# A change to a kernel

A Trainium2 kernel in Tile. Each change is traced through the code before it is run; then its result is given, and at the end why.

## The inputs

From the reference program:

~~~python
D_MODEL = 1024
BATCH = 1
SEQ = 1024
DEPTH = 2
DEC_BATCH = 1
DEC_SEQ = 32
PAST_LEN = 128
CHUNK = 64
N_META = 16
Q_BLOCK = 128
SCAN_BLOCK = 64
EPS = 1e-6
L2_EPS = 1e-6
GROUP_W = D_MODEL // 4
MIX_W = 4 * GROUP_W
A_HEADS = 4
A_NOPE = 64
A_ROPE = 32
A_V = GROUP_W // A_HEADS
A_QRANK = 192
A_KVRANK = 128
A_SCALE = (A_NOPE + A_ROPE) ** -0.5
ROPE_BASE = 10000.0
B_HEADS = 4
B_HD = GROUP_W // B_HEADS
B_W_LORA = 64
B_A_LORA = 64
B_G_LORA = 128
B_GN_EPS = 64e-5
C_HEADS = 4
C_P = GROUP_W // C_HEADS
C_GROUPS = 2
C_N = 64
C_CONV = 4
C_CONV_CH = GROUP_W + 2 * C_GROUPS * C_N
D_HEADS = 4
D_DK = GROUP_W // D_HEADS
D_DV = GROUP_W // D_HEADS
D_CONV = 4
D_CONV_CH = 3 * GROUP_W
D_FF = 2816
FFN_CONV = 3
A_COLS = A_QRANK + A_KVRANK + A_ROPE
B_COLS = 3 * GROUP_W + B_W_LORA + B_A_LORA + B_G_LORA
C_COLS = GROUP_W + C_CONV_CH + C_HEADS
D_COLS = D_CONV_CH + GROUP_W + 2 * D_HEADS
IN_COLS = A_COLS + B_COLS + C_COLS + D_COLS
_first_inputs = setup_inputs
~~~

The reference program's inputs, by name, type and shape:

~~~text
x_prompt: float32 [1, 1024, 1024]
x_sample: float32 [1, 32, 1024]
cache_mla_ckv: float32 [2, 1, 128, 128]
cache_mla_krope: float32 [2, 1, 128, 32]
state_rwkv: float32 [2, 1, 4, 64, 64]
state_rwkv_shift: float32 [2, 1, 1024]
state_ssd: float32 [2, 1, 4, 64, 64]
state_ssd_conv: float32 [2, 1, 3, 512]
state_gdn: float32 [2, 1, 4, 64, 64]
state_gdn_conv: float32 [2, 1, 3, 768]
state_ffn_conv: float32 [2, 1, 2, 5632]
meta_tokens: float32 [16, 1024]
norm1_g: float32 [2, 1024]
w_in: float32 [2, 1024, 3180]
a_gq: float32 [2, 192]
a_wuq: float32 [2, 192, 384]
a_gkv: float32 [2, 128]
a_wuk: float32 [2, 128, 256]
a_wuv: float32 [2, 128, 256]
a_gout: float32 [2, 256]
b_mu: float32 [2, 1024]
b_w0: float32 [2, 256]
b_w2: float32 [2, 64, 256]
b_a0: float32 [2, 256]
b_a2: float32 [2, 64, 256]
b_g2: float32 [2, 128, 256]
b_kk: float32 [2, 256]
b_ka: float32 [2, 256]
b_rk: float32 [2, 4, 64]
b_gnw: float32 [2, 256]
b_gnb: float32 [2, 256]
c_convw: float32 [2, 4, 512]
c_convb: float32 [2, 512]
c_dtb: float32 [2, 4]
c_alog: float32 [2, 4]
c_d: float32 [2, 4]
c_gnorm: float32 [2, 256]
d_convw: float32 [2, 4, 768]
d_alog: float32 [2, 4]
d_dtb: float32 [2, 4]
d_gnorm: float32 [2, 64]
w_out: float32 [2, 1024, 1024]
norm2_g: float32 [2, 1024]
f_wup: float32 [2, 1024, 5632]
f_convw: float32 [2, 3, 5632]
f_wdown: float32 [2, 2816, 1024]
final_g: float32 [1024]
~~~

## The kernel

This version passes the check below. Parts that the changes do not touch are left out, as marked.

~~~python
import math
import numpy as np
import concourse.bass as bass
import concourse.tile as tile
from concourse import mybir
F32 = mybir.dt.float32
F32R = mybir.dt.float32r
AF = mybir.ActivationFunctionType
ALU = mybir.AluOpType
AX = mybir.AxisListType
PSUM = bass.MemoryType.PSUM
DRAM = bass.MemoryType.DRAM
# ... lines 13 to 23 left out
TH = HS + NPR
XBLK = [(0, 308), (308, 384), (692, 384)]
HBLK = [(0, 320), (320, 384), (704, 384)]
NBLK = 3
BATCH = [(0, 0, 3), (0, 3, 2), (1, 5, 3), (1, 8, 3), (2, 11, 3), (2, 14, 3)]
NSLOT = 17
DFF = 2816
NFF = 22
FG = [(2 * i, 2) for i in range(NFF // 2)]
NF = 5
TI = 800
RB = 0.4
RC = 3.0
RA = 1.0
# ... lines 38 to 43 stand in the diff
KH = 4
EPS = 1e-6
A_SCALE = 96 ** -0.5
DEC = math.exp(-0.5)
BIG = 2.0 ** 62
NEG = -1e30
SIDES = ("right", "left")
B_ORDER = [f"b{i}" for i in (6, 7, 0, 1, 2, 3, 4, 5)]
FIRST = B_ORDER[:NF]
_A, _B, _C, _D = 0, 352, 1376, 2148
CPERM = [64 * (2 * g + a) + d for a in range(2) for g in range(2) for d in range(64)]
def _win_cols():
    r = lambda a, n: list(range(a, a + n))
# ... lines 57 to 74 left out
WIN_IDX = {n: i for i, n in enumerate(WIN_ORDER)}
# ... lines 76 to 78 left out
for _n, _k in (("g1", 8), ("g2", 8), ("mu", 8), ("w0", 2), ("a0", 2), ("kk", 2), ("ka", 2), ("rk", 2), ("gnw", 2),
# ... lines 80 to 93 left out
for _n, _k in (("ones", 128), ("cst", 8), ("ident", 128), ("blk", 128), ("mb", 256), ("mk", 256), ("mm", 128), ("sneg", 64),
# ... lines 95 to 98 left out
def _consts():
    c = np.zeros((P, NC0), np.float32)
    def put(n, a):
        o, k = _C0[n]
        a = np.asarray(a, np.float32).reshape(a.shape[0], -1)
        assert a.shape[1] == k, (n, a.shape, k)
        c[:a.shape[0], o:o + k] = a
    put("ident", np.eye(128))
# ... lines 107 to 144 left out
    cs = np.zeros((128, 8))
    cs[:] = [1.0, EPS, 64e-5, math.log(0.125), 0, 0, 0, 0]
    put("cst", cs)
    return c
def _rope_tables():
    half = 16
    inv = np.power(np.float32(10000.0), -np.arange(half, dtype=np.float32) / np.float32(half)).astype(np.float32)
    pos = np.zeros(TH, np.float32)
    pos[:NS] = 128 + np.arange(NS)
    pos[HS:] = np.arange(NPR) - NM
    ang = (pos[None, :] * inv[:, None]).astype(np.float32)
    cos, sin = np.cos(ang), np.sin(ang)
    c32 = np.concatenate([cos, cos], 0)
    s32 = np.concatenate([-sin, sin], 0)
    return np.stack([np.tile(c32, (4, 1)), np.tile(s32, (4, 1))], 1).astype(np.float32)
MPB = dict(u=11, U=5, v=2, i=4, w=9, w1=2, w2=1, w4=1, w5=1, xc=2, a0=1, ld=1, k=4, st=3)
MPD = dict(u=14, U=4, v=3, i=5, w=4, w1=2, w2=1, w4=1, w5=1, xc=2, ld=1, k=4, st=3)
# ... lines 162 to 168 stand in the diff
class Net:
    def __init__(self, nc, tc, io):
# ... lines 171 to 176 stand in the diff
        return f"{s}_{self.n}"
    def cc(self, n, lo=0, k=None, p0=0, p1=P):
        o, kk = _C0[n]
        k = kk - lo if k is None else k
        return self.const[p0:p1, o + lo:o + lo + k]
    def vec(self, n, i, p0=0, p1=P):
        o, k = _V[n]
        return self.vecs[p0:p1, o + i:o + i + 1]
    def vecr(self, n):
        o, k = _V[n]
        return self.vecs[:, o:o + k]
    def wv(self, n, i, p0=0, p1=P):
        o, k = _W[n]
        return self.drv[p0:p1, o + i:o + i + 1]
    def wvr(self, n):
        o, k = _W[n]
        return self.drv[:, o:o + k]
    def one(self, p0=0, p1=P):
        return self.cc("cst", 0, 1, p0, p1)
# ... lines 196 to 202 stand in the diff
        self.nc.vector.tensor_tensor(out, a, b, op=ALU.mult)
    def stt(self, out, a, s, b, op0, op1):
        self.nc.vector.scalar_tensor_tensor(out, a, s, b, op0=op0, op1=op1)
    def ts(self, out, a, s1, s2=None, op0=ALU.mult, op1=None):
        if s2 is None:
            self.nc.vector.tensor_scalar(out, a, s1, None, op0=op0)
        else:
            self.nc.vector.tensor_scalar(out, a, s1, s2, op0=op0, op1=op1)
    def cp(self, out, in_):
        self.nc.vector.tensor_copy(out, in_)
    def acp(self, out, in_):
        self.nc.scalar.copy(out, in_)
    def dma(self, out, in_):
        self.nc.sync.dma_start(out=out, in_=in_)
    def rsqrt(self, out, in_, scale, eps, tmp):
        p0, p1 = 0, out.shape[0]
        self.act(tmp, in_, AF.Ln, scale=scale, bias=self.cc("cst", eps, 1, p0, p1))
        self.act(out, tmp, AF.Exp, scale=-0.5)
    def sigmoid_from_exp(self, out, e):
        self.ts(e, e, BIG, 1.0, ALU.min, ALU.add)
# ... lines 223 to 230 left out
    def load_w(self, src, n=1024, act_hi=True, pool=None):
# ... lines 232 to 238 left out
        self.dma(raw[:, :n] if len(src.shape) == 2 else raw.rearrange("p (m c) -> p m c", m=src.shape[1]), src)
        self.split(hi[:, :n], lo[:, :n], raw[:, :n], act_hi)
        return hi, lo
    def dense(self, ps, w, xs, c0, n, off=0, first=True, last=True):
        hi, lo = w
        nk = len(xs)
        for k, (xh, xl) in enumerate(xs):
            a, b = off + k * P, off + (k + 1) * P
            self.mm(ps, hi[:, a:b], xh[:, c0:c0 + n], start=first and k == 0, stop=False)
# ... lines 248 to 251 left out
    def mean_sq(self, xt, n, late=False):
        t = lambda tag: self.sp.tile([P, 384], F32, tag=tag, name=self.nm(tag))
        ps = self.pp.tile([P, 512], F32, tag="g", name=self.nm("nps"))
        accs = [t("na") for _ in range(2)]
        if late:
            for k in range(KD):
                sq = t("nt")
                self.act(sq[:, :n], xt[k], AF.Square)
                self.mm(ps[:, :n], self.cc("ones"), sq[:, :n], k == 0, k == KD - 1)
        else:
            for e in range(2):
                acc = accs[e]
                self.act(acc[:, :n], xt[4 * e], AF.Square)
                for k in range(4 * e + 1, 4 * e + 4):
                    sq = t("nt")
                    self.act(sq[:, :n], xt[k], AF.Square)
                    (self.nc.vector, self.nc.gpsimd)[e].tensor_tensor(acc[:, :n], acc[:, :n], sq[:, :n], op=ALU.add)
            self.tt(accs[0][:, :n], accs[0][:, :n], accs[1][:, :n], ALU.add)
            self.mm(ps[:, :n], self.cc("ones"), accs[0][:, :n])
# ... lines 271 to 273 left out
    def norm(self, xt, b, hs):
        n = XBLK[b][1]
        r = self.mean_sq(xt, n)
        for k in range(KD):
            t = self.sp.tile([P, 384], F32, tag="nt", name=self.nm("nt"))
            self.stt(t[:, :n], xt[k], self.vec("g1", k), r[:, :n], ALU.mult, ALU.mult)
# ... lines 280 to 288 left out
    def norm2(self, xt, b):
        n = XBLK[b][1]
        r = self.mean_sq(xt, n, b == 2)
        def scale(k):
            t = xt[k] if b else self.sp.tile([P, 384], F32, tag="nt", name=self.nm("nt"))[:, :n]
            self.stt(t, xt[k], self.vec("g2", k), r[:, :n], ALU.mult, ALU.mult)
# ... lines 295 to 302 left out
    def w_in_tile(self, l, nme, hs, done, pool=None):
        with self.tc.high_priority(HPO):
            w = self.load_w(self.io["win"][l, WIN_IDX[nme]], pool=pool)
        def block(b):
# ... lines 307 to 309 left out
            with self.tc.high_priority(HPO):
                done(nme, b, n, ps)
        return block
    def raw_tile(self, nme, b, n, ps, hist, h):
# ... lines 314 to 319 left out
        self.acp(rt[:, 3:3 + n], ps[:, :n])
# ... lines 321 to 327 left out
    def done_b(self, nme, b, n, ps):
# ... lines 329 to 332 left out
        self.stt(o[:, :n], rt[:, 2:2 + n], self.vec("mu", i), o[:, :n], ALU.mult, ALU.add)
# ... lines 334 to 342 left out
    def done_conv(self, nme, b, n, ps, i, hist, cw, bias, ocv, dst):
# ... lines 344 to 350 left out
        for w in (2, 1, 0):
            self.stt(t[:, :n], rt[:, w:w + n], self.vec(cw, 4 * i + w), t[:, :n], ALU.mult, ALU.add)
# ... lines 353 to 376 left out
    def done_a(self, nme, b, n, ps):
# ... lines 378 to 381 left out
        self.acp(t[0:r, :n], ps[0:r, :n])
        if i == 2:
            self.cp(self.sm[96:108, c0:c0 + n], ps[96:108, :n])
            self.smalls(b)
        self.dma(self.ain[b][0:r, i, :n], t[0:r, :n])
    def smalls(self, b):
# ... lines 388 to 399 left out
        self.stt(sp, q(tmp, 0), 0.0, sp, ALU.max, ALU.add)
        self.ts(q(tmp, 2), sp, self.wv("nal", 0, 0, 12))
        for bi, (blk, s0, ns) in enumerate(BATCH):
            if blk == b:
                w = 64 * ns
                cs = slice(64 * s0 - c0, 64 * s0 - c0 + w)
                self.nc.vector.tensor_tensor_scan(cum[:, cs], self.cc("scan", 0 if bi == 0 else 64, w, 64, 76),
                                                  q(tmp, 2)[:, cs], 0.0, op0=ALU.mult, op1=ALU.add)
# ... lines 408 to 410 left out
        for src, sel, c, k in ((self.sm[64:76], (64, 76), 0, 4), (self.sm[0:12], (0, 12), 4, 2)):
            ps = self.pp.tile([P, 512], F32, tag="e", name=self.nm("colp"))
            pv = ps[:, :ns * k].rearrange("p (s c) -> p s c", c=k)
            for half in range(2):
                for s in range(ns):
                    self.mm(pv[64 * half:64 * half + 64, s], src[:, 64 * (s0 + s):64 * (s0 + s) + 64],
                            self.cc("selc", 6 * half + c, k, *sel))
            self.cp(self.cols[:, s0:s0 + ns, c:c + k], pv)
    def attn_setup(self, l):
        t = lambda tag, shape, a: a.tile(shape, F32, tag=tag, name=self.nm(tag))
        q = self.aq
        self.wukv = t("wukv", [P, 512], q)
        self.dma(self.wukv, self.io["wukv"][l])
        cckv = t("cckv", [P, 128], q)
        self.dma(cckv, self.io["cckv"][l])
        ckr = t("ckr", [P, 128], q)
        self.dma(ckr[64:96], self.io["ckr"][l])
        self.wuq0 = t("wuq0", [P, 512], q)
        self.wuq1 = t("wuq1", [P, 512], q)
        self.dma(self.wuq0, self.io["wuq"][l, 0:128])
        self.dma(self.wuq1[0:64], self.io["wuq"][l, 128:192])
# ... lines 432 to 437 left out
        self.cp(self.K[64:96, :, NPR:NPR + 128], ckr[64:96].unsqueeze(1).to_broadcast([32, 4, 128]))
        self.k_nope(cckv, 0, 128, NPR)
        self.v_tile(cckv[:, 0:128], 9)
    def k_nope(self, src, s0, n, dst):
        for p in range(2):
            ps = self.pp.tile([P, 512], F32, tag="g", name=self.nm("kps"))
            self.mm(ps[:, :n], self.wukv[:, 128 * p:128 * p + 128], src[:, s0:s0 + n])
            self.acp(self.K[0:64, 2 * p, dst:dst + n], ps[0:64, :n])
            self.acp(self.K[0:64, 2 * p + 1, dst:dst + n], ps[64:128, :n])
    def v_tile(self, src, i, n=P):
        ps = self.pp.tile([P, 512], F32, tag="g", name=self.nm("vps"))
        self.mm(ps[0:n, :256], src, self.wukv[:, 256:512])
        self.acp(self.V[0:n, i].rearrange("p r (b d) -> p r b d", b=3)[:, :, 0:3:2, :],
                 ps[0:n, :256].rearrange("p (r b d) -> p r b d", r=2, b=2))
    def attn_prep(self, l, b):
        c0, n = HBLK[b]
        t = lambda tag, shape=(P, 384): self.aq.tile(list(shape), F32, tag=tag, name=self.nm(tag))
# ... lines 455 to 460 left out
        self.dma(rope[:, :, :n], self.io["rope"][:, :, c0:c0 + n])
# ... lines 462 to 464 left out
        ps = pg()
        self.mm(ps[:, :n], self.cc("ones"), sq[:, :n])
        r = t("at")
        self.rsqrt(r[:, :n], ps[:, :n], 1.0 / 128, 1, sq[:, :n])
        self.stt(cn[:, :n], cn[:, :n], self.vec("gkv", 0), r[:, :n], ALU.mult, ALU.mult)
        self.dma(self.io["o_ckv"][l][:, c0:c0 + n], cn[:, :n])
        ps = pg()
        self.mm(ps[64:96, :n], self.cc("perm", 0, 32, 64, 96), mix[64:96, :n])
# ... lines 473 to 476 left out
        self.tt(kr[64:96, :n], kr[64:96, :n], kr2[64:96, :n], ALU.add)
        self.dma(self.io["o_kr"][l][:, c0:c0 + n], kr[64:96, :n])
        yield
        for a0, a1, dst in [(0, NS, NPR + 128), (HS, n, 0)] if b == 0 else [(0, n, c0 - HS)]:
            m = a1 - a0
            self.nc.gpsimd.tensor_copy(self.K[64:96, :, dst:dst + m],
                                       kr[64:96, a0:a1].unsqueeze(1).to_broadcast([32, 4, m]))
            self.k_nope(cn, a0, m, dst)
        if b == 0:
            self.v_tile(cn[:, 0:NS], 10, NS)
            ps = pg()
            for h in range(4):
                H, v = slice(32 * h, 32 * h + 32), slice(64 * h, 64 * h + 64)
                self.mm(ps[H, :256], cn[:, NS:64], self.wukv[:, 256:512])
                self.acp(self.V[H, 0, 0, 64 * (h % 2):64 * (h % 2) + 64], ps[H, v])
# ... lines 492 to 498 left out
        self.tt(sq0[0:64, :n], sq0[0:64, :n], sq1[0:64, :n], ALU.add)
        ps = pg()
        self.mm(ps[:, :n], self.cc("ones"), sq0[:, :n])
# ... lines 502 to 525 left out
    def attn_score(self, Q, h, c, nq, nk, s, pm, banks):
        nc = self.nc
        W = self.aq.tile([P, 1040], F32, tag="W", name=self.nm("W"))
# ... lines 529 to 548 left out
        M = nmx[0:nq, 0:1]
        if npc > 1:
            M = nmx[0:nq, 3:4]
            nc.vector.tensor_reduce(M, nmx[0:nq, 0:npc], axis=AX.X, op=ALU.min)
        for ps, k0, k1 in pcs:
# ... lines 554 to 557 left out
        self.nc.tensor.matmul(out, a, self.cc("ident"), start=True, stop=True, is_transpose=True)
    def attn_turn(self, srcs, nq, tag):
        ps = self.pp.tile([P, 512], F32, tag=tag, name=self.nm("trp"))
# ... lines 561 to 566 left out
    def attn_out(self, l, b):
# ... lines 568 to 576 left out
        st = None
        for u in units + [None]:
            new = None
            if u is not None:
                s, c, nq, nk, h = u
                if h == 0:
                    pm = self.aq.tile([P, 4, 32], F32, tag="pm", name=self.nm("pm"))
                    self.nc.gpsimd.memset(pm, 0.0)
                    O = self.pp.tile([P, 512], F32, tag="c", name=self.nm("O"))
                    st = pm, O
# ... lines 587 to 593 left out
        w, r = (self.aq.tile([P, 1040], F32, tag="W", name=self.nm("W")) for _ in range(2))
        sq = w[:, 0:768].rearrange("p (a n) -> p a n", a=2)
        self.act(sq[:, :, :n], oc[:, :, :n], AF.Square)
        ps = self.pp.tile([P, 512], F32, tag="h", name=self.nm("aps"))
# ... lines 598 to 604 left out
    def attn_value(self, s, c, nq, nk, h, pm, O, W, banks, oc):
# ... lines 606 to 609 left out
        for i in range(0, len(src), 4):
            part = src[i:i + 4]
# ... lines 612 to 615 left out
        ps = self.pp.tile([P, 512], F32, tag="h", name=self.nm("trp"))
# ... lines 617 to 627 left out
        for hh in range(2):
            D, S = slice(64 * hh, 64 * hh + 64), slice(64 - 64 * hh, 128 - 64 * hh)
            self.act(r[D, :, :nq], O4[S, hh, :, :nq], AF.Ln)
        self.act(r[:, :, :nq], r[:, :, :nq], AF.Exp, scale=-1.0)
        for hh in range(2):
            D = slice(64 * hh, 64 * hh + 64)
# ... lines 634 to 642 left out
    def u(self, s, shape=(P, 384)):
        return self.mp.tile(list(shape), F32, tag="u", name=self.nm(s))
# ... lines 645 to 647 left out
        return self.mp.tile(list(shape), F32, tag="U", name=self.nm(s))
    def w(self, s, shape):
        return self.mp.tile(list(shape), F32, tag="w", name=self.nm(s))
# ... lines 651 to 654 left out
    def st(self, s):
        return self.mp.tile([P, 2, 64], F32, tag="st", name=self.nm(s))
    def w2(self, s):
        return self.mp.tile([P, 256], F32, tag="w2", name=self.nm(s))
    def ps(self, tag, s="mps"):
        t = self.pm[tag]
        if len(t) > 1:
            self.pk = 1 - self.pk
            t = t[self.pk]
        return self.pp.tile([P, 512], F32, tag=t, name=self.nm(s))
    def head_sums(self, x, W, tag="g"):
        ps = self.ps(tag)
# ... lines 667 to 670 left out
    def tok(self, src, n, s):
        ps = self.ps("g", s)
# ... lines 673 to 679 left out
    def inv_base(self, LM, n):
# ... lines 681 to 683 left out
        L = LM.rearrange("p a s t d -> p (a s) t d")[:, :, 0, :]
# ... lines 685 to 692 left out
        D = self.dp.tile([q, P, 16], F32, tag=f"ivd{self.pm['t']}{n}", name=self.nm("ivd"), bufs=4)
# ... lines 694 to 696 left out
        X, XT = XX[:, 0], XX[:, 1]
# ... lines 698 to 722 left out
    def inv_levels(self, LM, xc, n):
        q = 2 * n
        L = LM.rearrange("p a s t d -> p (a s) t d")[:, :, 0, :]
# ... lines 726 to 733 left out
        X, XT = full
        H = [slice(0, 64), slice(64, 128)]
# ... lines 736 to 738 left out
        bank = lambda s: self.ps("i", s)[:, :64 * q].rearrange("p (q d) -> p q d", d=64)
        N = v(self.iv("ivn"))
        self.mul(N, L, self.cc("m16").unsqueeze(1).to_broadcast([P, q, 64]))
        ps = bank("ivP")
# ... lines 743 to 748 left out
        ps = bank("ivQ")
# ... lines 750 to 755 left out
        ps = bank("ivR")
# ... lines 757 to 762 left out
        ps = bank("ivP")
# ... lines 764 to 769 left out
        ps = bank("ivR")
# ... lines 771 to 780 left out
        self.R = self.st("R")
        self.dma(self.R, self.io["s_rwkv"][l])
    def b_front(self, l, bi):
        nc = self.nc
        blk, s0, n = BATCH[bi]
        W = 64 * n
        c0 = 64 * s0
        off = c0 - HBLK[blk][0]
        first = bi == 0
        X = self.mp.tile([P, 8, 192], F32, tag="ld", name=self.nm("bx"))
# ... lines 791 to 794 left out
        g4 = lambda t: t[:, :2 * W].rearrange("p (a s t) -> p a s t", a=2, s=n)
# ... lines 796 to 803 left out
        for p in range(2):
            cs = slice(128 * p, 128 * p + 128)
# ... lines 806 to 809 left out
        for p in range(2):
            cs = slice(128 * p, 128 * p + 128)
# ... lines 812 to 822 left out
        for c_ in (0, W):
            nc.vector.tensor_tensor_scan(cum[:, c_:c_ + W], self.cc("scan", 0 if first else 64, W), sw[:, c_:c_ + W],
                                         0.0, op0=ALU.mult, op1=ALU.add)
# ... lines 826 to 828 left out
        if first:
            m = 4
            h5 = c4[:, :, 0, :].rearrange("p a (e t) -> p a e t", e=2)
            self.cp(inn[:, :, 0:2], h5[:, :, :, 15])
            self.cp(inn[:, :, 2:4], c4[:, :, 1:3, 31])
            self.tt(h5, h5, inn[:, :, 0:2].unsqueeze(3).to_broadcast([P, 2, 2, 32]), ALU.subtract)
            self.tt(c4[:, :, 1:3], c4[:, :, 1:3], inn[:, :, 2:4].unsqueeze(3).to_broadcast([P, 2, 2, 64]), ALU.subtract)
        else:
            m = n
            self.cp(inn[:, :, 0:n], c4[:, :, :, 31])
# ... lines 839 to 842 left out
        if first:
            self.cp(end[:, :, 0:2], g4(E1)[:, :, 0, 31:64:32])
            self.cp(end[:, :, 2:4], g4(E1)[:, :, 1:3, 63])
        else:
            self.cp(end[:, :, 0:n], g4(E1)[:, :, :, 63])
# ... lines 848 to 853 left out
        self.act(sq[:, :2 * W], hs, AF.Ln, bias=self.cc("cst", 1, 1))
        self.act(sq[:, :2 * W], sq[:, :2 * W], AF.Exp, scale=-0.5)
        for p in range(2):
            self.stt(f(kk)[:, p], k[:, p], vec("kk", p), f(sq)[:, p], ALU.mult, ALU.mult)
        yield
        k2 = self.u("k2")
        for p in range(2):
            self.ts(f(k2)[:, p], f(a)[:, p], vec("ka", p), self.wv("oka", p), ALU.mult, ALU.add)
        self.mul(f(k2), f(k2), k)
        AR = self.U("AR", (P, 2, n, 2, 64))
# ... lines 864 to 866 left out
        if first:
# ... lines 868 to 875 left out
        if first:
            A0 = self.mp.tile([P, 2, 2, 64], F32, tag="a0", name=self.nm("A0"))
            nc.gpsimd.memset(A0, 0.0)
            self.cp(A0[:, :, :, 0:32], AR[:, :, 0, :, 0:32])
        bv = self.u("bv")
        for p in range(2):
            self.stt(f(bv)[:, p], r[:, p], vec("rk", p), f(k2)[:, p], ALU.mult, ALU.mult)
        hs = self.head_sums(f(bv), W)
        self.tt(f(bv), hs.rearrange("p (a w) -> p a w", a=2), v, ALU.mult)
        yield
        vt, bt, kt = self.u("vt"), self.u("bt"), self.u("kt")
        for src, dst, e in ((v, vt, 0), (f(be), bt, 1), (f(ka), kt, 0)):
            ps = self.tok(src, n, "tok")
            (self.cp if e else self.acp)(g4(dst), ps)
# ... lines 890 to 892 left out
        for src, dst, mask in ((be, Lb, "mb"), (ka, Lk, "mk")):
            for p in range(2):
                ps = self.ps("g", "gram")
                pv = ps[:, :128 * n].rearrange("p (s x) -> p s x", s=n)
                for j in range(n):
                    for h in range(2):
                        H = slice(64 * h, 64 * h + 64)
                        self.mm(pv[H, j], f(src)[H, p, 64 * j:64 * j + 64], AR[H, p, j].rearrange("p t d -> p (t d)"))
                d3 = dst[:, p].rearrange("p s t d -> p s (t d)")
                gen = self.cc(mask, 128, 128).unsqueeze(1)
                if first:
                    self.mul(d3[:, 0], pv[:, 0], self.cc(mask, 0, 128))
                    self.mul(d3[:, 1:n], pv[:, 1:n], gen.to_broadcast([P, n - 1, 128]))
                else:
                    self.mul(d3, pv, gen.to_broadcast([P, n, 128]))
                yield
        xc = self.inv_base(Lb, n)
        return dict(xc=xc, AR=AR, A0=A0 if first else None, Lb=Lb, Lk=Lk, vt=vt, bt=bt, kt=kt, bv=bv, gate=gate, inn=inn, end=end)
    def b_inv(self, l, bi, c):
        c["TT"] = yield from self.inv_levels(c["Lb"], c["xc"], BATCH[bi][2])
    def b_chain(self, l, bi, c):
        blk, s0, n = BATCH[bi]
        W = 64 * n
        c0 = 64 * s0
        first = bi == 0
# ... lines 918 to 921 left out
        HS_ = [slice(0, 64), slice(64, 128)]
        R = self.R
# ... lines 924 to 926 left out
        for j in range(n):
            segs = [(0, 32), (32, 64)] if (first and j == 0) else [(0, 64)]
            Rin = self.k("Rin")
            self.tt(Rin, R, inn[:, :, segi:segi + 1].to_broadcast([P, 2, 64]), ALU.mult)
            st = A0 if first and j == 0 else AR[:, :, j]
            wp_ = self.ps("c")
            wv = wp_[:, :128].rearrange("p (a d) -> p a d", a=2)
            for p in range(2):
                for h, H in enumerate(HS_):
                    self.mm(wv[H, p], Lk[H, p, j, 0], vt[H, p, j], True, False)
                for h, H in enumerate(HS_):
                    self.mm(wv[H, p], st[H, p, 0], Rin[H, p], False, True)
            Ws = self.k("Ws")
            self.cp(Ws, wv)
            up = self.ps("c")
            uv = up[:, :128].rearrange("p (a d) -> p a d", a=2)
            for p in range(2):
                for H in HS_:
                    self.mm(uv[H, p], TT[H, p, j], Ws[H, p])
            Us = self.k("Us")
            self.act(Us, uv, AF.Copy, scale=-1.0)
            for si, (a0, a1) in enumerate(segs):
                sp_ = self.ps("c")
                sv = sp_[:, :128].rearrange("p (a d) -> p a d", a=2)
                for p in range(2):
                    for h, H in enumerate(HS_):
                        S = slice(64 * h + a0, 64 * h + a1)
                        self.mm(sv[H, p], kt[S, p, j], vt[S, p, j], True, False)
                    for h, H in enumerate(HS_):
                        S = slice(64 * h + a0, 64 * h + a1)
                        self.mm(sv[H, p], bt[S, p, j], Us[S, p], False, True)
                Rn = self.st("R")
                if si == 0:
                    self.tt(Rn, Rin, sv, ALU.add)
                    self.mul(Rn, Rn, end[:, :, segi:segi + 1].to_broadcast([P, 2, 64]))
                else:
                    self.tt(Rn, sv, end[:, :, segi:segi + 1].to_broadcast([P, 2, 64]), ALU.mult)
                segi += 1
                R = Rn
                if first and j == 0 and si == 0:
                    self.dma(self.io["o_srwkv"][l, 0], Rn)
            ov = self.ps("c")[:, :128].rearrange("p (a d) -> p a d", a=2)
            for p in range(2):
                for h, H in enumerate(HS_):
                    self.mm(ov[H, p], vt[H, p, j], Lk[H, p, j, 1], True, False)
                for h, H in enumerate(HS_):
                    self.mm(ov[H, p], Us[H, p], Lb[H, p, j, 1], False, False)
                for h, H in enumerate(HS_):
                    self.mm(ov[H, p], Rin[H, p], st[H, p, 1], False, True)
            self.acp(o4[:, :, j], ov)
            yield
        self.R = R
        if bi == len(BATCH) - 1:
            self.dma(self.io["o_srwkv"][l, 1], R)
        W2 = slice(0, 2 * W)
        hs = self.head_sums(f(oc), W, "c")
        self.stt(oc[:, W2], hs, -1.0 / 64, oc[:, W2], ALU.mult, ALU.add)
        self.act(mu[:, W2], oc[:, W2], AF.Square)
        hs = self.head_sums(f(mu), W, "c")
        self.act(mu[:, W2], hs, AF.Ln, scale=1.0 / 64, bias=self.cc("cst", 2, 1))
        self.act(mu[:, W2], mu[:, W2], AF.Exp, scale=-0.5)
        self.mul(oc[:, W2], oc[:, W2], mu[:, W2])
        for p in range(2):
            self.act(f(oc)[:, p], f(oc)[:, p], AF.Identity, scale=vec("gnw", p), bias=vec("gnb", p))
        self.tt(oc[:, W2], oc[:, W2], bv[:, W2], ALU.add)
        self.mul(oc[:, W2], oc[:, W2], gate[:, W2])
        self.y_out(1, f(oc), c0, W)
    def d_setup(self, l):
        self.S = self.st("S")
        self.dma(self.S, self.io["s_gdn"][l])
    def decays(self, sel, col, s0, n, first, strict):
        W = 64 * n
        cs = slice(64 * s0, 64 * s0 + W)
        gp = self.ps("g", "gp")
        for p in range(2):
            self.mm(gp[:, p * W:p * W + W], self.cc(sel, 128 * p, 128, 64, 76), self.sm[64:76, cs])
        Eg, x = self.u("Eg"), self.u("dx")
        g4 = lambda t: t[:, :2 * W].rearrange("p (a s t) -> p a s t", a=2, s=n)
        self.act(Eg[:, :2 * W], gp[:, :2 * W], AF.Exp)
        gc = self.cols[:, s0:s0 + n, col:col + 2].rearrange("p s a -> p a s").unsqueeze(3).to_broadcast([P, 2, n, 64])
        self.tt(g4(x), g4(gp), gc, ALU.subtract)
        if first:
            self.tt(g4(x)[:, :, 0], g4(x)[:, :, 0], self.cc("mm", 0, 64).unsqueeze(1).to_broadcast([P, 2, 64]), ALU.min)
# ... lines 1010 to 1013 left out
        if strict:
            D = self.U("D", (P, 2, n, 2, 64))
            inc = D[:, :, :, 1, :]
            self.act(inc, g4(x), AF.Exp)
            self.tt(D[:, :, :, 0, :], inc, self.cc("sneg").unsqueeze(1).unsqueeze(1).to_broadcast([P, 2, n, 64]), ALU.mult)
        else:
            D = self.u("D")
            inc = g4(D)
            self.act(inc, g4(x), AF.Exp)
        self.cp(last[:, :, 0:n], inc[:, :, :, 63])
        if first:
            for h in range(2):
                H = slice(64 * h, 64 * h + 32)
                self.cp(last[H, :, 0], inc[H, :, 0, 31])
        return Eg, D, last
    def mmb(self, n):
        return self.cc("mm", 64, 64).unsqueeze(1).unsqueeze(1).to_broadcast([P, 2, n, 64])
    def d_front(self, l, bi):
        nc = self.nc
        blk, s0, n = BATCH[bi]
        W = 64 * n
        c0 = 64 * s0
        off = c0 - HBLK[blk][0]
        first = bi == 0
        X = self.mp.tile([P, 6, 192], F32, tag="ld", name=self.nm("dx"))
# ... lines 1039 to 1041 left out
        g4 = lambda t: t[:, :2 * W].rearrange("p (a s t) -> p a s t", a=2, s=n)
        sl = lambda x: x.rearrange("p a (s t) -> p a s t", s=n)
        W2 = slice(0, 2 * W)
        Eg, D, last = self.decays("selD", 0, s0, n, first, True)
        bp = self.ps("g", "bp")
        for p in range(2):
            self.mm(f(bp)[:, p], self.cc("selD", 128 * p, 128, 32, 44), self.sm[32:44, c0:c0 + W])
# ... lines 1049 to 1053 left out
        self.act(rq[:, W2], hs, AF.Ln, bias=self.cc("cst", 1, 1))
        self.act(rq[:, W2], rq[:, W2], AF.Exp, scale=-0.5, bias=self.cc("cst", 3, 1))
# ... lines 1056 to 1058 left out
        self.act(rq[:, W2], hs, AF.Ln, bias=self.cc("cst", 1, 1))
        self.act(rq[:, W2], rq[:, W2], AF.Exp, scale=-0.5)
        self.mul(f(Kn), k, f(rq))
        yield
        self.tt(KQ[:, :, :, 0, :], g4(Kn), g4(bp), ALU.mult)
        Vb, Kg, Qg = self.u("Vb"), self.u("Kg"), self.u("Qg")
        self.tt(f(Vb), v, f(bp), ALU.mult)
        self.mul(g4(Kg), KQ[:, :, :, 0, :], g4(Eg))
        self.mul(g4(Qg), KQ[:, :, :, 1, :], g4(Eg))
        if first:
            nc.gpsimd.memset(g4(Kg)[:, :, 0, 32:64], 0.0)
            nc.gpsimd.memset(g4(Qg)[:, :, 0, 32:64], 0.0)
        vt, kd = self.u("vt"), self.u("kd")
        self.acp(g4(vt), self.tok(f(Vb), n, "tok"))
        yield
        self.mul(g4(kd), self.tok(f(Kn), n, "tok"), last[:, :, 0:n].unsqueeze(3).to_broadcast([P, 2, n, 64]))
        vt, kd = g4(vt), g4(kd)
        yield
        L = self.U("L", (P, 2, n, 2, 64))
        for p in range(2):
            ps = self.ps("g", "gram")
            pv = ps[:, :128 * n].rearrange("p (s x) -> p s x", s=n)
            for j in range(n):
                for h in range(2):
                    H = slice(64 * h, 64 * h + 64)
                    self.mm(pv[H, j], f(Kn)[H, p, 64 * j:64 * j + 64], KQ[H, p, j].rearrange("p t d -> p (t d)"))
            self.mul(L[:, p].rearrange("p s t d -> p s (t d)"), pv, D[:, p].rearrange("p s t d -> p s (t d)"))
            yield
        xc = self.inv_base(L, n)
        return dict(xc=xc, Eg=Eg, L=L, vt=vt, kd=kd, Kg=Kg, Qg=Qg)
    def d_inv(self, l, bi, c):
        c["TT"] = yield from self.inv_levels(c["L"], c["xc"], BATCH[bi][2])
    def d_chain(self, l, bi, c):
        blk, s0, n = BATCH[bi]
        W = 64 * n
        c0 = 64 * s0
        first = bi == 0
        Eg, L, vt, kd, Kg, Qg, TT = (c[k] for k in ("Eg", "L", "vt", "kd", "Kg", "Qg", "TT"))
        f = lambda t: t[:, :2 * W].rearrange("p (a w) -> p a w", a=2)
        g4 = lambda t: t[:, :2 * W].rearrange("p (a s t) -> p a s t", a=2, s=n)
        W2 = slice(0, 2 * W)
# ... lines 1100 to 1102 left out
        HS_ = [slice(0, 64), slice(64, 128)]
        S = self.S
        oc, sq = self.v("oc"), self.v("osq")
        for j in range(n):
            segs = [(0, 32), (32, 64)] if (first and j == 0) else [(0, 64)]
            zp = self.ps("c")
            zv = zp[:, :128].rearrange("p (a d) -> p a d", a=2)
            for p in range(2):
                for H in HS_:
                    self.mm(zv[H, p], g4(Kg)[H, p, j], S[H, p])
            Zs = self.k("Zs")
            self.tt(Zs, vt[:, :, j], zv, ALU.subtract)
            up = self.ps("c")
            uv = up[:, :128].rearrange("p (a d) -> p a d", a=2)
            for p in range(2):
                for H in HS_:
                    self.mm(uv[H, p], TT[H, p, j], Zs[H, p])
# ... lines 1120 to 1132 stand in the diff
                    for p in range(2):
                        self.stt(Sn[:, p], S0[:, p], f(Eg)[:, p, e:e + 1], sv[:, p], ALU.mult, ALU.add)
                else:
                    self.cp(Sn, sv)
# ... lines 1137 to 1148 stand in the diff
        if bi == len(BATCH) - 1:
            self.dma(self.io["o_sgdn"][l, 1], S)
        self.act(sq[:, W2], oc[:, W2], AF.Square)
        hs = self.head_sums(f(sq), W, "c")
        self.act(sq[:, W2], hs, AF.Ln, scale=1.0 / 64, bias=self.cc("cst", 1, 1))
        self.act(sq[:, W2], sq[:, W2], AF.Exp, scale=-0.5)
        self.stt(oc[:, W2], oc[:, W2], self.vec("dgn", 0), sq[:, W2], ALU.mult, ALU.mult)
        self.mul(oc[:, W2], oc[:, W2], z[:, W2])
        self.y_out(3, f(oc), c0, W)
    def c_setup(self, l):
        self.T = self.st("T")
        self.dma(self.T, self.io["s_ssd"][l])
    def c_front(self, l, bi):
        nc = self.nc
        blk, s0, n = BATCH[bi]
        W = 64 * n
        c0 = 64 * s0
        off = c0 - HBLK[blk][0]
        first = bi == 0
        X = self.mp.tile([P, 6, 192], F32, tag="ld", name=self.nm("cx"))
        self.dma(X[:, 0:6, :W], self.cin[blk][:, :, off:off + W])
        x, z, Bm, Cm = X[:, 0:2, :W], X[:, 2:4, :W], X[:, 4, :W], X[:, 5, :W]
        f = lambda t: t[:, :2 * W].rearrange("p (a w) -> p a w", a=2)
        g4 = lambda t: t[:, :2 * W].rearrange("p (a s t) -> p a s t", a=2, s=n)
        W2 = slice(0, 2 * W)
        HS_ = [slice(0, 64), slice(64, 128)]
        Eg, D, last = self.decays("selC", 2, s0, n, first, False)
        Ce = self.u("Ce")
        self.mul(f(Ce), Cm.unsqueeze(1).to_broadcast([P, 2, W]), f(Eg))
        if first:
# ... lines 1179 to 1198 stand in the diff
        self.tt(g4(xe), g4(xd), last[:, :, 0:n].unsqueeze(3).to_broadcast([P, 2, n, 64]), ALU.mult)
        return dict(x=x, z=z, Eg=Eg, xd=xd, xe=xe, M=M, Ce=Ce, btv=btv)
    def c_inv(self, l, bi, c):
        yield
    def c_chain(self, l, bi, c):
        blk, s0, n = BATCH[bi]
        W = 64 * n
        c0 = 64 * s0
        first = bi == 0
        x, z, Eg, xd, xe, M, Ce, btv = (c[k] for k in ("x", "z", "Eg", "xd", "xe", "M", "Ce", "btv"))
        f = lambda t: t[:, :2 * W].rearrange("p (a w) -> p a w", a=2)
        g4 = lambda t: t[:, :2 * W].rearrange("p (a s t) -> p a s t", a=2, s=n)
# ... lines 1211 to 1245 stand in the diff
        for a in range(2):
            self.stt(f(y)[:, a], x[:, a], self.vec("cd", a), f(y)[:, a], ALU.mult, ALU.add)
        self.mul(f(y), f(y), z)
        self.act(sq[:, W2], y[:, W2], AF.Square)
        ps = self.ps("c", "rms")
        for a in range(2):
            self.mm(ps[:, :W], self.cc("ones"), f(sq)[:, a], a == 0, a == 1)
        r = self.v("r")
        self.rsqrt(r[:, :W], ps[:, :W], 1.0 / 256, 1, sq[:, :W])
        for a in range(2):
            self.stt(f(y)[:, a], f(y)[:, a], self.vec("cgn", a), r[:, :W], ALU.mult, ALU.mult)
        self.y_out(2, f(y), c0, W)
    def pipeline(self, l, g, lag):
        front, inv, chain = (getattr(self, f"{g}_{s}") for s in ("front", "inv", "chain"))
        st = {}
        nb = len(BATCH)
        for i in range(nb + 2 * lag):
            if lag and i >= 2 * lag:
                yield from chain(l, i - 2 * lag, st.pop(i - 2 * lag))
            if lag and lag <= i < nb + lag:
                yield from inv(l, i - lag, st[i - lag])
            if i < nb:
                st[i] = yield from front(l, i)
            if not lag:
                yield from inv(l, i, st[i])
                yield from chain(l, i, st.pop(i))
# ... lines 1272 to 1300 left out
    def w_part(self, l, b, src, xt=None, ys=None):
        c0, n = XBLK[b]
        ys = ys or self.y_tiles((1, 2), b)
        for m in range(KD):
            if m % 2 == 0:
                w = self.load_w(self.io["wout"][l, m // 2, 0])
# ... lines 1307 to 1313 left out
            self.tt(x, x, ps[:, :n], ALU.add)
# ... lines 1315 to 1327 left out
    def w_out(self, l, xdram):
        sa, sb = SIDES[l % 2], SIDES[1 - l % 2]
        xq = self.new("xq", {f"x{p}": 2 for p in range(KD // 2)}, side=sa)
        fq = self.new("fq", dict(x=KD // 2, y=8, g=4), side=sa)
        xt = {}
        for b in [*range(NFB, NBLK), *range(NFB)]:
            part = b >= NFB
            if part:
                ys = self.y_tiles((1, 2), b)
            xt[b] = self.x_block(xq if b else fq, b, xdram if part else self.xpart, None if b else "x")
            if part:
# ... lines 1339 to 1352 left out
        ws = [self.load_w(self.io["wout"][l, m2, 1], pool=None if m2 < 2 else fq) for m2 in range(4)]
        ya = {b: self.y_tiles((0,), b) for b in range(2)}
        for b in range(NBLK):
# ... lines 1356 to 1359 left out
            for m in range(KD):
# ... lines 1361 to 1364 left out
                with self.tc.high_priority(HPO):
                    self.tt(xt[b][m], xt[b][m], ps[:, :n], ALU.add)
                self.dma(self.xres[m][:, c0:c0 + n], xt[b][m])
            if b == 0:
                self.aq.release()
                self.ap.release()
                self.ha = self.new("ha", dict(h0=16, h1=8), side=sb)
                self.h0 = self.pairs(self.ha, 308, KD, "h0")
                self.h1 = self.pair_tiles(self.ha, KD, "h1")
            if b == 2:
                with self.tc.high_priority(HPO):
# ... lines 1376 to 1390 left out
        H = KH // 2
# ... lines 1392 to 1402 left out
        for p in range(H):
            self.tt(a21[p], a21[p], a22[p], ALU.add)
# ... lines 1405 to 1414 left out
    def ffn_w(self, l, j):
        raws, ws = [], []
        for i in range(2):
            raw = self.wp.tile([P, 1024], F32, tag="wraw", name=self.nm("wraw"))
            self.dma(raw, self.io["wup"][l, 2 * j + i])
# ... lines 1420 to 1428 left out
        g(B11, B22, B11, ALU.add)
        g(B21, B21, B11, ALU.subtract)
        src = (B11, B12, B22, B21)
        T = [self.ffn_t(j, i) for i in range(2)]
        for t, x in zip(T, src):
            self.split(*t, x)
        yield
        T += [self.ffn_t(j, i) for i in range(2, 4)]
        for t, x in zip(T[2:], src[2:]):
            self.split(*t, x)
        yield ws, T
    def ffn(self, l, after):
        io = self.io
        sa = SIDES[l % 2]
        wt = self.wt = self.new("wt", dict(whi=2, wlo=2, rt=4, hb=3), side=sa)
# ... lines 1444 to 1447 left out
        W = {}
        H = {}
        def conv(rt, src, hist, i2, n):
# ... lines 1451 to 1453 left out
            for wi in (1, 0):
                self.stt(t[:, :n], rt[:, 1 + wi:1 + wi + n], self.vecs[:, o0 + 3 * i2 + wi:o0 + 3 * i2 + wi + 1],
                         t[:, :n], ALU.mult, ALU.add)
# ... lines 1457 to 1464 left out
        def up0(j):
            with self.tc.high_priority(HPO):
# ... lines 1467 to 1476 left out
            for i in range(2):
# ... lines 1478 to 1481 left out
                self.acp(rt[:, 3:3 + n], ps[:, :n])
# ... lines 1483 to 1486 left out
        def up12(j):
            n = 384
            (G, V), (T2, T1, T3, T4) = W.pop(j)
# ... lines 1490 to 1499 left out
            p6, p5, p7 = product("g", T2, S2), product("c", T1, S1), product("h", T3, S3)
            self.acp(c1, product("g", G, A11))
            self.tt(u2, p6, c1, ALU.add)
            self.tt(u4, p5, u2, ALU.add)
            self.tt(u3, p7, u2, ALU.add)
            self.tt(r(1, 1), p5, u3, ALU.add)
            self.tt(r(1, 0), product("e", T4, A22), u3, ALU.add)
            self.tt(r(0, 0), product("i", G, A12, 512), c1, ALU.add)
            self.tt(r(0, 1), product("g", V, S4, 512), u4, ALU.add)
# ... lines 1509 to 1526 left out
        xq = self.new("xe", {f"x{p}": 2 for p in range(KD // 2)}, side=sa)
        gq = self.new("gq", dict(gr=3), side=sa)
# ... lines 1529 to 1595 left out
    def mixers(self, l, hs, xdram):
# ... lines 1597 to 1600 left out
        pc, pb = new("mc", MPC, side=sb), new("mb", MPB, side=sb)
        self.mp, self.pm = pb, PMB
        self.b_setup(l)
        def rest():
# ... lines 1605 to 1612 left out
            cp = self.under(self.pipeline(l, "c", 0), pc, PMC)
# ... lines 1614 to 1664 left out
    def first(self, l, hs, pool):
# ... lines 1666 to 1692 left out
    def run(self):
        nc, tc, io = self.nc, self.tc, self.io
        with tc.tile_pool(name="cp", bufs=1) as cp_, tc.tile_pool(name="wp", bufs=2) as wp, \
# ... lines 1696 to 1762 left out
        return self.pool.tile(shape, dtype, tag=tag, name=name, bufs=self.bufs.get(tag, 1))
# ... lines 1764 to 1850 left out
def _unpack(o):
# ... lines 1852 to 1857 left out
    for k, e in (("s", 0), ("p", 1)):
# ... lines 1859 to 1863 left out
        cc = cv(o["o_cconv"][:, :, e], 3)[..., np.argsort(CPERM + list(range(256, 512)))]
        res[k] += [b, sh, c, cc, d, cv(o["o_dconv"][:, :, e], 3), fc]
    return tuple(np.ascontiguousarray(a) for a in [yp, ys] + res["p"] + res["s"])
def _build(nc, shapes):
    io = {n: nc.dram_tensor(n, s, F32, kind="ExternalInput").ap() for n, s in shapes.items()}
    for n, s in _OUTS.items():
        io[n] = nc.dram_tensor(n, s, F32, kind="ExternalOutput").ap()
# ... lines 1871 to 1880 left out
~~~

## The check

Each version is built for the chip and then run in the instruction-level simulator with its race detector on. The run must end, and the outputs must be finite and agree with the reference within bounds. A version can fail by a data race, a semaphore race, a deadlock, NaN or inf, wrong values, a read of memory that it has not written, or a refusal by the build. The simulator fills memory that was never written with NaN and refuses most reads of bytes that still belong to an earlier tile. Tile gives a tile its slot at its first write; tiles of one tag take their slots in the order in which the code first writes them, while other ready work may be reordered; a deadlock over slots is found when the kernel is built. The race detector takes semaphore waits and drains, with what follows from them, as order. Queue order serves between TensorE's matmuls and transposes, except in the row-tile case below; on another engine it does not order a compute instruction's write after an earlier compute instruction's read, whatever the distance. It also counts as data races, when nothing orders them, two engines on one PSUM bank and 32-partition quadrant, reads included; two matmuls from different row tiles of one tiling mode into one bank and quadrant; and two Pool instructions in which different Q7 cores both read or both write the same 16 partitions, the cores being counted from each operand's start partition. A wait on an engine's compute instruction covers its earlier compute instructions. Most reads of SBUF or PSUM bytes last written under another tensor's name are refused, padding included.

## Change 1, to the kernel above

~~~diff
--- before.py
+++ after.py
@@ -38,6 +38,7 @@
 RW = 0.8
 RD = 0.6
 HPO = 3000
+HPG = 3000
 SPB = 7
 NFB = 2
 NTB = 2
@@ -162,7 +163,7 @@
 PMB = dict(g="g", c="ch", i="i", t="b")
 PMD = dict(g="d", c="e", i="i", t="d")
 PMC = dict(g="e", c="e")
-MPC = dict(u=6, v=3, w=2, ld=1, st=3)
+MPC = dict(u=6, v=3, w=2, ld=1, st=5)
 APB = dict(Q=3)
 AQB = dict(araw=2, at=5, cn=2)
 ARB = dict(W=2, pt=2, nmx=3, pm=2)
@@ -171,6 +172,7 @@
         self.nc, self.tc, self.io = nc, tc, io
         self.pk = 0
         self.n = 0
+        self.run_of = None
         self.prev = {}
     def nm(self, s):
         self.n += 1
@@ -196,7 +198,14 @@
     def act(self, out, in_, f, scale=1.0, bias=0.0):
         self.nc.scalar.activation(out, in_, f, bias=bias, scale=scale)
     def mm(self, out, lhsT, rhs, start=True, stop=True):
-        self.nc.tensor.matmul(out, lhsT, rhs, start=start, stop=stop)
+        small = max(lhsT.shape[0], lhsT.shape[1]) <= 64
+        key = out.tensor.name if small else None
+        if small and key == self.run_of:
+            with self.tc.high_priority(HPG):
+                self.nc.tensor.matmul(out, lhsT, rhs, start=start, stop=stop)
+        else:
+            self.nc.tensor.matmul(out, lhsT, rhs, start=start, stop=stop)
+        self.run_of = key
     def tt(self, out, a, b, op):
         self.nc.vector.tensor_tensor(out, a, b, op=op)
     def mul(self, out, a, b):
@@ -1120,13 +1129,24 @@
             Us = self.k("Us")
             self.acp(Us, uv)
             S0 = S
-            for si, (a0, a1) in enumerate(segs):
-                sp_ = self.ps("c")
-                sv = sp_[:, :128].rearrange("p (a d) -> p a d", a=2)
+            sp_ = self.ps("c")[:, :256].rearrange("p (s a d) -> p s a d", s=2, a=2)
+            def state(sv, a0, a1):
                 for p in range(2):
                     for h, H in enumerate(HS_):
                         R = slice(64 * h + a0, 64 * h + a1)
                         self.mm(sv[H, p], kd[R, p, j], Us[R, p])
+            state(sp_[:, 0], *segs[0])
+            ov = sp_[:, 1]
+            for p in range(2):
+                for H in HS_:
+                    self.mm(ov[H, p], Us[H, p], L[H, p, j, 1], True, False)
+                for H in HS_:
+                    self.mm(ov[H, p], S0[H, p], g4(Qg)[H, p, j], False, True)
+            for si, (a0, a1) in enumerate(segs):
+                sv = sp_[:, 0]
+                if si:
+                    sv = self.ps("c")[:, :128].rearrange("p (a d) -> p a d", a=2)
+                    state(sv, a0, a1)
                 Sn = self.st("S")
                 if si == 0:
                     e = 64 * j + a1 - 1
@@ -1137,12 +1157,6 @@
                 S = Sn
                 if first and j == 0 and si == 0:
                     self.dma(self.io["o_sgdn"][l, 0], Sn)
-            ov = self.ps("c")[:, :128].rearrange("p (a d) -> p a d", a=2)
-            for p in range(2):
-                for H in HS_:
-                    self.mm(ov[H, p], Us[H, p], L[H, p, j, 1], True, False)
-                for H in HS_:
-                    self.mm(ov[H, p], S0[H, p], g4(Qg)[H, p, j], False, True)
             self.acp(g4(oc)[:, :, j], ov)
             yield
         self.S = S
@@ -1179,20 +1193,19 @@
             nc.gpsimd.memset(f(Ce)[:, :, 32:64], 0.0)
         ps = self.ps("g", "gram")
         pv = ps[:, :W].rearrange("p (s t) -> p s t", s=n)
+        pb = ps[:, W:2 * W].rearrange("p (s d) -> p s d", s=n)
         for j in range(n):
             for H in HS_:
                 self.mm(pv[H, j], Bm[H, 64 * j:64 * j + 64], Cm[H, 64 * j:64 * j + 64])
+        for j in range(n):
+            for h, H in enumerate(HS_):
+                self.mm(pb[H, j], Bm[H, 64 * j:64 * j + 64], self.cc("ident", 64 * h, 64, 64 * h, 64 * h + 64))
         M = self.u("M")
         self.tt(g4(M), pv.unsqueeze(1).to_broadcast([P, 2, n, 64]), g4(D), ALU.mult)
         bt = self.u("bt")
         btv = bt[:, :W].rearrange("p (s d) -> p s d", s=n)
+        self.acp(btv, pb)
         yield
-        ps = self.ps("g", "tok")
-        pv = ps[:, :W].rearrange("p (s d) -> p s d", s=n)
-        for j in range(n):
-            for h, H in enumerate(HS_):
-                self.mm(pv[H, j], Bm[H, 64 * j:64 * j + 64], self.cc("ident", 64 * h, 64, 64 * h, 64 * h + 64))
-        self.acp(btv, pv)
         xd, xe = self.u("xd"), self.u("xe")
         dt = self.cols[:, s0:s0 + n, 4:6].rearrange("p s a -> p a s").unsqueeze(3).to_broadcast([P, 2, n, 64])
         self.tt(g4(xd), self.tok(x, n, "tok"), dt, ALU.mult)
@@ -1211,35 +1224,46 @@
         W2 = slice(0, 2 * W)
         HS_ = [slice(0, 64), slice(64, 128)]
         y, sq = self.v("y"), self.v("ysq")
+        segs = [(j, a0, a1) for j in range(n) for a0, a1 in ([(0, 32), (32, 64)] if first and j == 0 else [(0, 64)])]
+        def part(sv, j, a0, a1):
+            for g in range(2):
+                R = slice(64 * g + a0, 64 * g + a1)
+                self.mm(sv[HS_[g]], btv[R, j], g4(xe)[R, :, j])
+        T1 = None
+        if first:
+            s1 = self.ps("c")[:, :128].rearrange("p (a d) -> p a d", a=2)
+            part(s1, *segs[1])
+            T1 = self.st("T")
+            self.cp(T1, s1)
+        sv = self.ps("c")[:, :128 * len(segs)].rearrange("p (s a d) -> p s a d", a=2, d=64)
+        for i, g in enumerate(segs):
+            if not (first and i == 1):
+                part(sv[:, i], *g)
         T = self.T
+        before = {}
+        for i, (j, a0, a1) in enumerate(segs):
+            before.setdefault(j, T)
+            if a0 == 0:
+                Tn = self.st("T")
+                e = 64 * j + a1 - 1
+                for a in range(2):
+                    self.stt(Tn[:, a], T[:, a], f(Eg)[:, a, e:e + 1], sv[:, i, a], ALU.mult, ALU.add)
+            else:
+                Tn = T1
+            T = Tn
+            if first and i == 0:
+                self.dma(self.io["o_sssd"][l, 0], Tn)
+        yield
+        yv = self.ps("c")[:, W2].rearrange("p (a w) -> p a w", a=2)
         for j in range(n):
-            segs = [(0, 32), (32, 64)] if (first and j == 0) else [(0, 64)]
             cs = slice(64 * j, 64 * j + 64)
-            yv = self.ps("c")[:, :128].rearrange("p (a d) -> p a d", a=2)
             for a in range(2):
                 for H in HS_:
-                    self.mm(yv[H, a], g4(xd)[H, a, j], g4(M)[H, a, j], True, False)
+                    self.mm(yv[H, a, cs], g4(xd)[H, a, j], g4(M)[H, a, j], True, False)
                 for H in HS_:
-                    self.mm(yv[H, a], T[H, a], f(Ce)[H, a, cs], False, True)
-            self.acp(f(y)[:, :, cs], yv)
-            T0 = T
-            for si, (a0, a1) in enumerate(segs):
-                sp_ = self.ps("c")
-                sv = sp_[:, :128].rearrange("p (a d) -> p a d", a=2)
-                for g in range(2):
-                    R = slice(64 * g + a0, 64 * g + a1)
-                    self.mm(sv[HS_[g]], btv[R, j], g4(xe)[R, :, j])
-                Tn = self.st("T")
-                if si == 0:
-                    e = 64 * j + a1 - 1
-                    for a in range(2):
-                        self.stt(Tn[:, a], T0[:, a], f(Eg)[:, a, e:e + 1], sv[:, a], ALU.mult, ALU.add)
-                else:
-                    self.cp(Tn, sv)
-                T = Tn
-                if first and j == 0 and si == 0:
-                    self.dma(self.io["o_sssd"][l, 0], Tn)
-            yield
+                    self.mm(yv[H, a, cs], before[j][H, a], f(Ce)[H, a, cs], False, True)
+        self.acp(f(y), yv)
+        yield
         self.T = T
         if bi == len(BATCH) - 1:
             self.dma(self.io["o_sssd"][l, 1], T)
~~~

### Trace

1. The diff, hunk by hunk.
- `HPG = 3000`: new constant.
- `MPC` `st=3` to `st=5`: two more slots of `[P, 2, 64]` fp32, 512 B per partition each.
- `self.run_of = None`: new state.
- `mm`: a small matmul whose output tensor name equals the previous one's is traced under `high_priority(HPG)`.
- `d_chain`: `sv` and `ov` become columns 0:128 and 128:256 of one PSUM tile `sp_` (PMD `c="e"`); the `ov` matmuls move ahead of the state update; the old `ov` block goes.
- `c_front`: `pv` and `pb` share one PSUM tile (PMC `g="e"`), columns 0:W and W:2W; the "tok" tile goes.
- `c_chain`: all state parts first (`s1`, `sv`, tag "e"), then the `T` chain (tag "st"), then one `yv` tile of 2W columns.

2. `mm`. Can priority reorder an accumulation group? Each `start=False` matmul writes the same bytes as its `start=True` partner, so Tile tracks a dependency between them. Different regions of one tile have no byte overlap, but within its bank two TensorE instructions keep queue order. In `ov`, the pair for p=0 and the pair for p=1 share a bank and quadrants; a p=1 start landing between the two p=0 matmuls would clear the bits. All matmuls after the first of a run take the same offset of 3000, which keeps their relative order when ready together. Readiness matters: `Us`, `L`, `S0`, `Qg` are all written before the first `state` matmul can start or earlier (`Us` feeds it; `Qg`, `L` come from `d_front`; `S0` fed `zv`). The first matmul of a run is unboosted, but it is a start on its own region and H half. In `b_chain`, `mm(wv[0:64, 0], ..., True, False)` is unboosted; the p=1 stop follows at boosted priority once `Rin` is ready. A p=0 start inside the p=1 group would be a wrong value, which that queue order rules out.

3. `d_chain`, trips other than the first slot. `segs = [(0, 64)]`. `state` reads `kd[0:64]`, `Us[0:64]` (row tile 0, K=64, M=64) into partitions 0:64, and rows 64:128 into partitions 64:128. The `ov` matmuls use `Us[H, p]`, `S0[H, p]`: the same row tile per H. Each quadrant of the bank sees one row tile. Accumulation: state matmuls are single groups; `ov` p=0 start, start, stop, stop, then p=1. The clearing of bits leaves finished `sv` data readable. Columns 0:256 fit 512. Values agree with the old code.

4. `d_chain`, `first and j == 0`. `segs[0] = (0, 32)`: R = 0:32 for h=0, 64:96 for h=1, K=32, M=64. The `ov` matmuls have K=64, a different tiling mode, starting at the same rows. The check counts only different row tiles of one tiling mode, so this pair is outside it. Segment (32, 64) takes a fresh `self.ps("c")`, another tile of tag "e". Slots: `sp_` is still live, since `self.acp(g4(oc)[:, :, j], ov)` is traced after the second tile's writes. With a single "e" slot, the second tile waits for the release of `sp_`, which needs the two `stt` and the `acp`. The `acp` does not depend on the second tile; ready work may be reordered, so no cycle forms. The bufs of `self.pp` are left out.

5. Two engines on `sp_`: VectorE `stt` reads `sv[:, p]`, ScalarE `acp` reads `ov`, same bank and quadrants. Both are views of one tensor, and Tile serialises same-bank pairs of two engines within a tensor. With that order following the trace, `acp` waits for `stt`, which needs a "st" slot for `Sn`: `S0` live, `Sn` new, then the second `Sn`, three of MPD `st=3`. The demand matches the count.

6. `c_front`. W is 192 or 128, so 2W ≤ 384 ≤ 512. `pv[H, j]` and `pb[H, j]` both use `Bm[H, ...]` as lhsT, with the identity block at partitions 64h:64h+64: one row tile per half. All are single matmuls on disjoint columns. VectorE reads `pv`, ScalarE reads `pb`, one tensor, serialised as in step 5. The "u" tiles are still first written in the order M, bt, xd, xe; `bt` is written before the `yield`, and both readers release the bank before it.

7. `c_chain`, batch 0: n=3, `segs = [(0,0,32), (0,32,64), (1,0,64), (2,0,64)]`. `s1` takes segs[1]: rows 32:64 into partitions 0:64, rows 96:128 into 64:128, alone in its tile as before. `sv` spans 128·4 = 512 columns, exactly one bank. i=0 writes columns 0:128 with K=32 from rows 0:32 and 64:96; i=2 and i=3 write 256:512 with K=64. Row tile 32 is kept out of this tile by `if not (first and i == 1)`. Columns 128:256 are unwritten, and `sv[:, i, a]` is read only under `a0 == 0`, so i=1 is never read.

8. State chain, batch 0. `before[0] = T` (loaded state); i=0 gives Tn0, sent to `o_sssd[l, 0]`; i=1 sets T = T1; `setdefault` keeps `before[0]`; `before[1] = T1`; i=2 gives Tn2 = `before[2]`; i=3 gives Tn3. The old code used T at the head of each j: identical. Decay index e = 31, 127, 191, as before. Live "st" tiles until the `yv` matmuls: T, T1, Tn0, Tn2, Tn3, five against `st=5`. Batch 1 (n=2): T plus two. Batches 2 to 5 (n=3): T plus three, four live. The count suffices everywhere.

9. `yv`. Shape [P, 2, W], 384 columns; `yv[H, a, cs]` at a·W + 64j. Groups per (j, a): start on both halves, stop on both halves. Readiness: the "e" tile order puts `yv` after `sv`; starts need only `xd`, `M`, and stops need `before[j]`. With one "e" slot, `yv` follows the release of `sv`, after every `stt`, so all operands are ready and order holds. With two slots, the j=2, a=0 stop could still wait on Tn2, and a start for j=2, a=1 issued before it would clear its bits. The old loop shared a across one bank with T late as well, so same-bank TensorE instructions rely on Tile's queue order within a tensor; that order also bears on the step 2 doubt. `acp(f(y), yv)` covers [P, 2, W], all written.

10. Tag "e" is shared by C and `smalls`; across the new `yield`s C holds no unread PSUM tile, since `sv` and `yv` are read before each. The extra 1 KiB of SBUF cannot be summed; the pool totals are left out. The changed number of yields alters only interleaving, whose driver is left out.

11. Weighing. No certain fault follows from the printed lines. Possible ones, by rank: no SBUF room for 1 KiB more; K=32 and K=64 writes in one bank. The riskiest new access is `sv` in `c_chain`, closed by `if not (first and i == 1)`, with `st=5` meeting the five live tiles. The forecast is a pass.

Verdict before the run: it passes the check (chance of passing: 66 in 100).

### Result

The version passed the check. It also gave the right result on a Trainium2 chip.

## Why change 1 passed

A near version failed with a data race:

~~~text
PsumBankConflict: PSUM bank conflict (core 0): PE WRITE(mps_760_4347) and the earlier PE WRITE(mps_760_4347) both use PSUM bank 4, partitions 0-31, and nothing orders them: the earlier instruction is PE instruction #2248 and engine PE is only synchronized with PE instructions through #2233. PSUM collision: two Tensor Engine matmuls from different row tiles (stationary operands at SBUF partitions 0 and 32, tiling mode 32x64) write the same PSUM bank quadrant (partitions 0-63 and 0-63) without ordering. The PE array runs different row tiles of one tiling mode concurrently; on trn2 this is NRT error 1004 (PSUM_COLLISION) at 4 or more fp32 columns per matmul and silently wrong sums at 1-2 column [cut]
~~~

From that version to this one:

~~~diff
--- before.py
+++ after.py
@@ -1130,11 +1130,12 @@
             self.acp(Us, uv)
             S0 = S
-            sp_ = self.ps("c")[:, :384].rearrange("p (s a d) -> p s a d", s=3, a=2)
-            for si, (a0, a1) in enumerate(segs):
+            sp_ = self.ps("c")[:, :256].rearrange("p (s a d) -> p s a d", s=2, a=2)
+            def state(sv, a0, a1):
                 for p in range(2):
                     for h, H in enumerate(HS_):
                         R = slice(64 * h + a0, 64 * h + a1)
-                        self.mm(sp_[H, si, p], kd[R, p, j], Us[R, p])
-            ov = sp_[:, 2]
+                        self.mm(sv[H, p], kd[R, p, j], Us[R, p])
+            state(sp_[:, 0], *segs[0])
+            ov = sp_[:, 1]
             for p in range(2):
                 for H in HS_:
@@ -1143,5 +1144,8 @@
                     self.mm(ov[H, p], S0[H, p], g4(Qg)[H, p, j], False, True)
             for si, (a0, a1) in enumerate(segs):
-                sv = sp_[:, si]
+                sv = sp_[:, 0]
+                if si:
+                    sv = self.ps("c")[:, :128].rearrange("p (a d) -> p a d", a=2)
+                    state(sv, a0, a1)
                 Sn = self.st("S")
                 if si == 0:
@@ -1222,20 +1226,29 @@
         y, sq = self.v("y"), self.v("ysq")
         segs = [(j, a0, a1) for j in range(n) for a0, a1 in ([(0, 32), (32, 64)] if first and j == 0 else [(0, 64)])]
-        sv = self.ps("c")[:, :128 * len(segs)].rearrange("p (s a d) -> p s a d", a=2, d=64)
-        for i, (j, a0, a1) in enumerate(segs):
+        def part(sv, j, a0, a1):
             for g in range(2):
                 R = slice(64 * g + a0, 64 * g + a1)
-                self.mm(sv[HS_[g], i], btv[R, j], g4(xe)[R, :, j])
+                self.mm(sv[HS_[g]], btv[R, j], g4(xe)[R, :, j])
+        T1 = None
+        if first:
+            s1 = self.ps("c")[:, :128].rearrange("p (a d) -> p a d", a=2)
+            part(s1, *segs[1])
+            T1 = self.st("T")
+            self.cp(T1, s1)
+        sv = self.ps("c")[:, :128 * len(segs)].rearrange("p (s a d) -> p s a d", a=2, d=64)
+        for i, g in enumerate(segs):
+            if not (first and i == 1):
+                part(sv[:, i], *g)
         T = self.T
         before = {}
         for i, (j, a0, a1) in enumerate(segs):
             before.setdefault(j, T)
-            Tn = self.st("T")
             if a0 == 0:
+                Tn = self.st("T")
                 e = 64 * j + a1 - 1
                 for a in range(2):
                     self.stt(Tn[:, a], T[:, a], f(Eg)[:, a, e:e + 1], sv[:, i, a], ALU.mult, ALU.add)
             else:
-                self.cp(Tn, sv[:, i])
+                Tn = T1
             T = Tn
             if first and i == 0:
~~~

The change packs several small matmul results into one PSUM tile, which is one bank. The weak place is the first slot of batch 0, split into `(0, 32)` and `(32, 64)`. Segment `(0, 32)` reads stationary rows 0:32 and 64:96; segment `(32, 64)` reads rows 32:64 and 96:128. Both write output partitions 0:64 and 64:128 with K=32, M=64.

The rule, from the message and the Trainium skill page "PSUM — Partial Sum Buffer", which agree: two matmuls from different row tiles of one tiling mode may not write one bank and quadrant unordered. Queue order does not serve there.

The near version wrote both segments into one tile, with `self.mm(sp_[H, si, p], kd[R, p, j], Us[R, p])` and `self.mm(sv[HS_[g], i], btv[R, j], g4(xe)[R, :, j])`. The message matches: stationary partitions 0 and 32, mode 32x64, output partitions 0-63 twice. The name `mps_760_4347` does not say which function; either holds such a pair.

The passing version keeps segment `(32, 64)` in its own tile: `if si: sv = self.ps("c")` in `d_chain`, and `s1` with `if not (first and i == 1)` in `c_chain`. The kernel before the change was protected alike, by `sp_ = self.ps("c")` inside the segment loop. The K=32 and K=64 writes that still share a bank are of different tiling modes, and the chip run was right.

The trace in hindsight. Steps 4 and 7 decided it: both found segment `(32, 64)` in a tile of its own, and step 11 named the guard. Step 9 is right that the old loop shared a across one bank with T late: each old `yv` tile held both a, and the a=1 start needed no T while the a=0 stop did. The new tile also spans several `before[j]`, and the step closed on that likeness and on a guess about Tile's order. Step 8 is false in counting `Tn0` live until the `yv` matmuls: after its `stt` only the DMA to `o_sssd` reads it, since i=1 sets `T = T1`, so five is an upper bound. Step 10 leaves out `d_chain`, which also takes tag "e" through `PMD`. Steps 4, 9 and 10 rested on left-out `self.pp` bufs and pool totals. The result settles the SBUF room and slot counts; Tile's queue order within a tensor keeps the groups of steps 2 and 9 in order, and mixed K writes did no harm in this build, chip run included.

To carry over. When a change merges matmul outputs into one PSUM bank, list for each output quadrant the start partition of every stationary operand and its tiling mode; two different starts in one mode on one quadrant need separate banks or quadrants, or a wait or an explicit drain between them, even on disjoint columns. Check the special first trip, where a slot is split into 32-row segments.
